# A change to a kernel

A Trainium2 kernel in raw Bass. Each change is traced through the code before it is run; then its result is given, and at the end why.

## The inputs

From the reference program:

~~~python
D_MODEL = 1024
BATCH = 1
SEQ = 1024
DEPTH = 2
HEAD_DIM = 32
SB_HEADS = 4
NSA_HEADS = 4
MOBA_HEADS = 4
Q_BLOCK = 128
SB_KTILE = 64
NSA_CMP_LEN = 32
NSA_CMP_STRIDE = 16
NSA_SEL_LEN = 64
NSA_TOP_N = 8
NSA_WINDOW = 512
MOBA_BLOCK = 256
MOBA_TOPK = 3
PEER_HEADS = 4
PEER_NKEYS = 128
PEER_N_EXPERTS = PEER_NKEYS * PEER_NKEYS
PEER_TOPK = 8
PEER_QDIM = 256
TOK_BLOCK = 128
N_BRANCHES = 3
SB_W = SB_HEADS * HEAD_DIM
NSA_W = NSA_HEADS * HEAD_DIM
MOBA_W = MOBA_HEADS * HEAD_DIM
IN_WIDTHS = (SB_W, SB_W, SB_W, NSA_W, HEAD_DIM, HEAD_DIM, HEAD_DIM, HEAD_DIM, HEAD_DIM, HEAD_DIM, 3 * NSA_HEADS, MOBA_W, HEAD_DIM, HEAD_DIM, N_BRANCHES * D_MODEL)
IN_WIDTH = sum(IN_WIDTHS)
DEEPNORM_ALPHA = (2.0 * DEPTH) ** 0.25
DEEPNORM_BETA = (8.0 * DEPTH) ** -0.25
LN_EPS = 1e-5
kernel_name = 'hybrid_sb_nsa_moba_peer_deepnorm'
_drawn_inputs = setup_inputs
def setup_inputs(seed: int = 0) -> dict:
    key = jax.random.key(seed)
    ks = jax.random.split(key, 20)
    L, D = DEPTH, D_MODEL
    nrm = lambda k, shape, s: s * jax.random.normal(k, shape, jnp.float32)
    return {
        'x': nrm(ks[0], (BATCH, SEQ, D), 1.0),
        'w_in': nrm(ks[1], (L, D, IN_WIDTH), D ** -0.5),
        'nsa_pe_k': nrm(ks[2], (L, NSA_CMP_LEN, HEAD_DIM), 0.02),
        'nsa_pe_v': nrm(ks[3], (L, NSA_CMP_LEN, HEAD_DIM), 0.02),
        'nsa_w_ck': nrm(ks[4], (L, NSA_CMP_LEN * HEAD_DIM, HEAD_DIM), (NSA_CMP_LEN * HEAD_DIM) ** -0.5),
        'nsa_w_cv': nrm(ks[5], (L, NSA_CMP_LEN * HEAD_DIM, HEAD_DIM), (NSA_CMP_LEN * HEAD_DIM) ** -0.5),
        'w_br_sb': nrm(ks[6], (L, SB_W, D), DEEPNORM_BETA * SB_W ** -0.5),
        'w_br_nsa': nrm(ks[7], (L, NSA_W, D), DEEPNORM_BETA * NSA_W ** -0.5),
        'w_br_moba': nrm(ks[8], (L, MOBA_W, D), DEEPNORM_BETA * MOBA_W ** -0.5),
        'w_out': nrm(ks[9], (L, D, D), DEEPNORM_BETA * D ** -0.5),
        'ln1_g': 1.0 + nrm(ks[10], (L, D), 0.01),
        'ln1_b': nrm(ks[11], (L, D), 0.01),
        'peer_wq': nrm(ks[12], (L, D, PEER_HEADS, PEER_QDIM), D ** -0.5),
        'peer_k1': nrm(ks[13], (L, PEER_HEADS, PEER_NKEYS, PEER_QDIM // 2), (PEER_QDIM // 2) ** -0.5),
        'peer_k2': nrm(ks[14], (L, PEER_HEADS, PEER_NKEYS, PEER_QDIM // 2), (PEER_QDIM // 2) ** -0.5),
        'peer_u': nrm(ks[15], (L, PEER_N_EXPERTS, D), D ** -0.5),
        'peer_v': nrm(ks[16], (L, PEER_N_EXPERTS, D), DEEPNORM_BETA * PEER_HEADS ** -0.5),
        'ln2_g': 1.0 + nrm(ks[17], (L, D), 0.01),
        'ln2_b': nrm(ks[18], (L, D), 0.01),
    }
def setup_inputs(seed=0):
    import zlib
    import numpy as np
    out = dict(_drawn_inputs(seed))
    spreads = {}
    factors = {'nsa_pe_k': 64.0, 'nsa_pe_v': 26.853, 'ln2_g': 9.409, 'ln2_b': 9.689}
    for name, (base, spread) in spreads.items():
        noise = np.random.default_rng([zlib.crc32(name.encode()), seed]).standard_normal(out[name].shape)
        drawn = base * np.exp(spread * noise) if base else spread * noise
        out[name] = __import__('jax').numpy.asarray(drawn.astype(out[name].dtype))
    for name, factor in factors.items():
        out[name] = (out[name] * factor).astype(out[name].dtype)
    return out
~~~

## The kernel

This version passes the check below. Parts that the changes do not touch are left out, as marked.

~~~python
from contextlib import ExitStack
import concourse.bass as bass
from concourse import mybir
F32 = mybir.dt.float32
BF16 = mybir.dt.bfloat16
I32 = mybir.dt.int32
U32 = mybir.dt.uint32
ALU = mybir.AluOpType
ACT = mybir.ActivationFunctionType
AX_X = mybir.AxisListType.X
P = 128
D = 1024
KC = D // P
SEQ = 1024
DEPTH = 2
HD = 32
NH = 4
CMP_STRIDE, CMP_LEN = 16, 32
NCMP = SEQ // CMP_STRIDE - 1
NSEL = SEQ // 64
NKEYS, TOPK, PH = 128, 8, 4
NEXP = PH * TOPK
# ... lines 23 to 29 left out
GT = 4
GW = GT * P
NG = DEPTH * SEQ // GW
TILES = SEQ // P
GATHER_SLOTS = 6
LATE_SLOTS = 9
ST = 2
NS = GT // ST
SECTIONS = [(g, s) for g in range(NG) for s in range(NS)]
SW = ST * P
ITEM = KC * 256
SLOT = 1024
RING = 4
GATES = 24
HALF_GATES = GATES // 2
PARTS = 4
CMP_W = KC * (2 * HD + 2)
PROJ = (2, 3, 4, 5, 1, 0)
PROJ_BANK = {2: 2, 3: 3, 4: 4, 5: 5, 1: 2, 0: 3}
C_ID, C_NTRI, C_NONE, C_PAST, C_BITS = 0, 128, 256, 384, 512
M_ID, M_NEG, M_KEEP, M_EDGE = 0, 128, 256, 384
# ... lines 51 to 60 left out
def constants():
# ... lines 62 to 87 left out
    c[R_BLOCK:R_BLOCK + NSEL, C_MH:C_MH + NH] = 1.0
    ka[R_POS, 0] = ka[64 + R_POS, 0] = ka[64 + R_POS, 1] = k - SEQ // 2
    ka[R_BLOCK:R_BLOCK + NSEL, 0] = k[None, :] // 64 == np.arange(NSEL)[:, None]
    c[64 + R_POS, C_KC:C_KC + 64] = CMP_STRIDE * np.arange(64) + CMP_LEN - 1 - SEQ // 2
    return c
UNITS = [(b, h) for h in range(NH) for b in ("win", "moba")] + [("slc", h) for h in range(NH)]
def row_chunks(u, i):
    if i < 4:
        return [(0, i + 1, 0)]
    if UNITS[u][0] == "win":
        return [(i - 4, 1, 0), (i - 3, 4, 128)]
    return [(0, i - 3, 0), (i - 3, 4, (i - 3) * P)]
def key_jobs(i):
# ... lines 101 to 136 stand in the diff
    out = [[("out", s, (k, part), 1.72) for part in range(PARTS)] for k in range(2 * ST)]
    return out[0] + out[1] + out[2] + [("mean", s, 0, 0.0)] + out[3][0:2] + [("norm", s, 0, 0.0)] + out[3][2:4] + [("mean", s, 1, 0.0)]
def query_steps(s, k):
    return [("query", s, (k, part), 1.72) for part in range(PARTS)]
def proj_steps(j):
    return [("proj", 0, (j, part), 1.72) for part in range(PARTS)]
def early_section():
    first = [("tanh", 0, 0, 0.0)] + [("gate", 0, (HALF_GATES, part), 0.0) for part in range(PARTS)]
    first += gate_steps(HALF_GATES + 1) + [("merge", 0, k, 1.5) for k in range(12)] + section_outs(0) + gate_steps(HALF_GATES + 2)
    second = [("norm", 0, 1, 0.0)] + gate_steps(HALF_GATES + 3)
    second += [("turn", 0, k, 1.5) for k in range(2 * ST)] + sum([query_steps(0, k) for k in range(4)], [])
    second += [("match", 0, k, 1.2) for k in range(2 * ST)] + [("route", 0, tt, 0.5) for tt in range(ST)]
    return first, second + sum([gate_steps(p) for p in range(HALF_GATES + 4, GATES)], [])
def head_steps(g):
    turns = [("hturn", 0, n, 1.5) for n in range(2 * GT)]
    proj = {j: proj_steps(j) for j in PROJ}
    vals = [("vals", 0, t, 3.3) for t in range(GT)]
    if g == 0:
        return turns + proj[2] + proj[3] + proj[4] + proj[5] + vals + proj[1] + proj[0]
    merge = [("merge", -1, k, 0.9) for k in range(12)]
    outs = section_outs(-1)
    norm = [("norm", -1, 1, 0.0)]
    turn = [("turn", -1, k, 1.5) for k in range(2 * ST)]
    query = [query_steps(-1, k) for k in range(4)]
    match = [("match", -1, k, 1.2) for k in range(2 * ST)]
    route = [("route", -1, tt, 0.5) for tt in range(ST)]
    steps = [("tanh", -1, 0, 0.0)]
    if g == NG:
        steps += merge + outs + turn[0:2] + norm + turn[2:4]
        return steps + sum(query, []) + match + route
    steps += turns[0:2]
    for n in range(6):
        steps += [merge[n], turns[2 + n]]
    steps += merge[6:8]
    for n in range(4):
        steps += [proj[2][n], merge[8 + n]]
# ... lines 173 to 206 stand in the diff
    out = []
    for g in range(NG + 1):
        if g > 0:
            out += [("br", 2 * g - 1, b) for b in (2, 1, 0)] + [("o", 2 * g - 1, n) for n in range(4, 8)]
        if g < NG:
            out += [("v", g, h) for h in range(2)] + [("a0", g, h) for h in range(2)] + [("gate", g, n) for n in GATES_FIRST]
            out += [("br", 2 * g, b) for b in (2, 1, 0)] + [("o", 2 * g, n) for n in range(8)]
            out += [("gate", g, n) for n in GATES_NEXT] + [("q", 2 * g, n) for n in range(8)] + [("k", 2 * g)]
            out += [("gate", g, n) for n in GATES_LAST]
# ... lines 216 to 218 left out
RING_AT = {item: n for n, item in enumerate(RING_ORDER)}
HEAD_KINDS = ("hturn", "proj", "vals", "squeeze")
SECTION_KINDS = ("tanh", "merge", "out", "mean", "norm", "turn", "query", "match", "route")
ROW_KINDS = ("zc", "score", "turn_c", "chosen", "shift")
def row_numbers():
    use, read, order, reads = {}, {}, [], 0
    for g in range(NG):
        for kind, t, a, _ in STEPS[g]:
            if kind in ROW_KINDS:
                key = (kind, GT * g + t, a)
                use[key] = len(order)
                order.append(key)
                if kind != "turn_c":
                    reads += 1
                    read[key] = reads
    return use, read, order
ROW_USE, ROW_READ, ROW_ORDER = row_numbers()
def pairs_before(T):
    return sum(len(key_jobs(n % TILES)) for n in range(T))
def sb_before(T):
    i = T % TILES
    return (T // TILES) * (TILES * (TILES + 1) // 2) + i * (i + 1) // 2
BLOCKS = [(sec, table, ST * s + tt) for sec, (g, s) in enumerate(SECTIONS)
          for table, tt in (("u", 0), ("u", 1), ("v", 0), ("v", 1))]
SECTION_STEPS = 2 * ST * NEXP
ALL_STEPS = SECTION_STEPS * len(SECTIONS)
def cost(half, what):
# ... lines 246 to 264 stand in the diff
            kind, s, a, _ = what
            pe, dve = cost(g % 2, what)
            sec = NS * g + s
            if kind == "tanh" and sec >= NS:
                nxt = max(nxt, SECTION_STEPS * (sec - NS + 1) + 19)
            if kind == "gate" and a == (GATES - 4, 0) and 0 < g < NG - 1:
                nxt = max(nxt, SECTION_STEPS * (NS * g - 1) + 19)
# ... lines 272 to 278 stand in the diff
                own, k = nxt // (NS * SECTION_STEPS), nxt % (NS * SECTION_STEPS)
                due = started
                if own + 1 < NG and routed:
                    due = max(due, routed[own] + SPREAD * k * (routed[own + 1] - routed[own]) / (NS * SECTION_STEPS))
                if own == NG - 1 or True:
                    due = max(due, landed)
                if max(busy, due) + EXPERT_US > now + ahead:
                    break
                busy = max(busy, due) + EXPERT_US
                landed = max(landed, due, busy - GATHER_SLOTS * ROW_US) + ROW_US
                nxt += 1
            now = max(now, busy - ahead)
            out[(g, n)] = range(lo, nxt)
            if kind == "route" and a == ST - 1:
                ready, started = SECTION_STEPS * (sec + 1), busy + 8.0
                if s == 0:
                    times.append(started)
                    if g == NG - 1:
# ... lines 297 to 302 stand in the diff
    SHARES, ROUTED = expert_shares(ROUTED)
def row_slots():
    slots, uses, before, count, latest = [], [], [], {}, {}
    for n in range(ALL_STEPS):
        if n < WIDE_FROM:
            k = n % GATHER_SLOTS
        else:
            k = (n - WIDE_FROM) % (GATHER_SLOTS + LATE_SLOTS)
            k = GATHER_SLOTS + k if k < LATE_SLOTS else (WIDE_FROM + k - LATE_SLOTS) % GATHER_SLOTS
        count[k] = count.get(k, 0) + 1
        slots.append(k)
        uses.append(count[k])
        before.append(latest.get(k, -1))
# ... lines 316 to 320 left out
def by_tensor(n):
# ... lines 322 to 331 left out
def first_and_last(b, tensor):
    own = [e for e in range(NEXP) if by_tensor(NEXP * b + e) == tensor]
# ... lines 334 to 336 left out
def hybrid_layers(nc, consts, x_in, w_attn_a, w_attn_b, w_cmp, pe_cmp, w_merge, w_out, ln1, w_query,
# ... lines 338 to 340 left out
    with ctx:
        def sb(name, shape, dt=F32):
# ... lines 343 to 348 left out
        rows = sb("rows", [P, GATHER_SLOTS, D])
# ... lines 350 to 353 left out
        KA = sb("KA", [P, 2, SEQ])
        KN = sb("KN", [P, 64])
        k_sb = sb("k_sb", [P, SEQ])
        q_heads = sb("q_heads", [P, 2, NH, P])
        vc = sb("vc", [64, HD])
        vals = sb("vals", [P, TILES, 236])
# ... lines 360 to 365 left out
        zc = sb("zc", [P, NH, 64])
# ... lines 367 to 385 left out
        parts = sb("parts", [P, 2, PH * 8], U32)
# ... lines 387 to 403 left out
        ck_sh = scratch[:, 1, 0:SEQ]
        cv_sh = scratch[:, 1, SEQ:2 * SEQ]
# ... lines 406 to 411 left out
        def bank(b):
            return ps[:, b, :]
# ... lines 414 to 436 left out
        masks = cst[:, C_BITS:C_BITS + 2 * P].bitcast(BF16)
# ... lines 438 to 470 left out
        early, later = scratch[:, 0, 0:ITEM], scratch[:, 0, ITEM:2 * ITEM]
# ... lines 472 to 492 left out
        def _(sp):
            def used(item):
# ... lines 495 to 507 left out
                else:
                    m, part = item[2] // PARTS, item[2] % PARTS
                    parts_done, done, twos = {"gate": (gate_part, gate_done, GATES // 2), "o": (out_part, out_done, 2),
# ... lines 511 to 513 left out
                    else:
                        sp.wait_ge(done, 2 * (twos * n + m) + 2)
            def chunks(w, lo, hi, width, h=None):
                c = slice(0, KC) if h is None else slice(KC // 2 * h, KC // 2 * (h + 1))
                return w[:, 0:KC * width].rearrange("p (c n) -> p c n", c=KC)[:, c, lo:hi]
            def load(*item):
                if item in RING_AT and RING_AT[item] >= RING:
                    used(RING_ORDER[RING_AT[item] - RING])
                view, landed, _ = home(item)
# ... lines 523 to 639 left out
        def _(pool):
# ... lines 641 to 657 left out
        def _(pe):
            pe.wait_ge(ident_landed, 16)
            def arrived(*item):
                view, landed, count = home(item)
                pe.wait_ge(landed, count)
# ... lines 663 to 673 left out
            def section(sec, kind, a):
# ... lines 675 to 677 left out
                if kind == "merge":
                    hf, b = a % 4 // 2, 2 - a // 4
                    if a == 0:
                        pe.wait_ge(oT_copied, GT * g + ST * (s_ + 1))
                        pe.wait_ge(gate_copied, GATES * g + (HALF_GATES + 2 if s_ == 0 else GATES))
# ... lines 683 to 685 left out
                    for n in range(2):
                        c = 2 * (a % 2) + n
                        mm = pe.matmul(piece(sec, kind, a)[:, SW * n:SW * (n + 1)], w[:, 512 * hf + P * c:512 * hf + P * (c + 1)], oT[:, b, toks],
                                       start=True, stop=True, skip_group_check=True)
                    mm.then_inc(merge_done, 1)
                elif kind == "out":
# ... lines 692 to 699 left out
                    for n in range(2):
                        c = 2 * part + n
                        mm = pe.matmul(piece(sec, kind, k), turned(0, c, t)[:, 0, :], w[:, 512 * n:512 * (n + 1)],
                                       start=(c == 0), stop=(c == KC - 1))
                    if part < 3 and k % ST == ST - 1:
                        mm.then_inc(out_part, 1)
                    if part == 3:
                        mm.then_inc(out_done, 1)
                elif kind == "turn":
# ... lines 709 to 711 left out
                    if a == 0 and s_ == 0:
                        pe.wait_ge(rows_read, ROW_READ[("shift", GT * g + GT - 1, 0)])
# ... lines 714 to 717 left out
                    for c in range(4):
                        kc = 4 * (a % 2) + c
                        mm = turn(piece(sec, kind, a)[:, P * c:P * (c + 1)], x1[:, t, P * kc:P * (kc + 1)])
                    mm.then_inc(x1_turned, 1)
                elif kind == "query":
# ... lines 723 to 729 left out
                    for c in range(2):
                        for n in range(2):
                            kc, lo = 2 * part + c, 512 * c + 256 * (k % 2) + P * n
                            mm = pe.matmul(piece(sec, kind, k)[:, SW * n:SW * (n + 1)], w[:, lo:lo + P],
                                           G[:, 1, s_, SW * kc:SW * (kc + 1)], start=(kc == 0 and n == 0), stop=(kc == KC - 1),
                                           skip_group_check=True)
                    if part < 3 and k % 2 == 1:
                        mm.then_inc(query_part, 1)
                    if part == 3:
                        mm.then_inc(query_done, 1)
                elif kind == "match":
# ... lines 741 to 746 left out
                    for c in range(4):
                        j = 4 * (a % 2) + c
                        mm = pe.matmul(piece(sec, kind, a)[:, P * c:P * (c + 1)], turned(2, j, t)[:, 0, :],
                                       w[:, P * j:P * (j + 1)], start=True, stop=True, skip_group_check=True)
                    mm.then_inc(scores_done, 1)
            def head(g, kind, a):
                half = g % 2
                if kind == "hturn":
# ... lines 755 to 762 left out
                    for c in range(4):
                        mm = turn(bank(a % 4)[:, P * c:P * (c + 1)], head_row(t)[:, P * (4 * hf + c):P * (4 * hf + c + 1)])
                    mm.then_inc(x_turned, 1)
                elif kind == "proj":
# ... lines 767 to 770 left out
                    if n >= 4 and part == 0:
                        pe.wait_ge(proj_copied, 6 * g + n - 3)
# ... lines 773 to 782 left out
                    for c in range(KC // PARTS * part, KC // PARTS * (part + 1)):
                        mm = pe.matmul(bank(PROJ_BANK[j])[0:cols.stop - cols.start, :], w[:, c - c0, cols], xT[:, c, :],
                                       start=(c == 0), stop=(c == KC - 1))
                    if part == PARTS - 1:
                        mm.then_inc(proj_done, 1)
                elif kind == "vals":
# ... lines 789 to 791 left out
                    for c in range(KC):
                        mm = pe.matmul(v_half(a), xT[:, c, P * a:P * (a + 1)], w[c // 4][:, c % 4, :],
                                       start=(c == 0), stop=(c == KC - 1), skip_group_check=True)
                    mm.then_inc(v_done, 1)
                elif kind == "squeeze":
                    pe.wait_ge(proj_copied, 6 * g + 6)
                    pe.wait_ge(v_copied, 2 * (g + 1))
                    nc_ = 31 if half == 0 else NCMP
                    pe.wait_ge(cmp_landed, 16 * (g + 1))
                    extra = last[:, KC * 160:]
                    wk_c = extra[:, 0:KC * HD].rearrange("p (c n) -> p c n", c=KC)
                    wv_c = extra[:, KC * HD:2 * KC * HD].rearrange("p (c n) -> p c n", c=KC)
                    pe_k = extra[:, 2 * KC * HD:2 * KC * HD + KC]
                    pe_v = extra[:, 2 * KC * HD + KC:2 * KC * HD + 2 * KC]
                    last_tok = CMP_STRIDE * (nc_ - 1) + 1
                    for c in range(KC):
                        pe.matmul(bank(0)[0:HD, 0:nc_], wk_c[:, c, :], ck_sh[:, 4 * c:4 * c + last_tok:CMP_STRIDE],
                                  start=(c == 0), stop=False)
                        mm = pe.matmul(bank(0)[0:HD, 0:nc_], wk_c[:, c, :], pe_k[:, c:c + 1].to_broadcast([P, nc_]),
                                       start=False, stop=(c == KC - 1))
                    mm.then_inc(cmp_done, 1)
                    for c in range(KC):
                        pe.matmul(bank(1)[0:nc_, 0:HD], cv_sh[:, 4 * c:4 * c + last_tok:CMP_STRIDE], wv_c[:, c, :],
                                  start=(c == 0), stop=False)
                        mm = pe.matmul(bank(1)[0:nc_, 0:HD], pe_v[:, c:c + 1].to_broadcast([P, nc_]), wv_c[:, c, :],
                                       start=False, stop=(c == KC - 1))
                    mm.then_inc(cmp_done, 1)
            for g in range(NG + 1):
                half = g % 2
                def row_bank(kind, T, a):
                    use = ROW_USE[(kind, T, a)]
                    if use >= 2:
                        before = ROW_ORDER[use - 2]
                        if before[0] == "turn_c":
                            pe.wait_ge(pc_copied, before[1] + 1)
                        else:
                            pe.wait_ge(rows_read, ROW_READ[before])
                    return bank(use % 2)
                for kind, t, a, _ in STEPS[g]:
# ... lines 831 to 835 left out
                    elif kind == "gate":
                        p, part = a
                        k = GATES * g + p
                        if part == 0:
# ... lines 840 to 845 left out
                            else:
                                pe.wait_ge(gate_copied, k - (p > HALF_GATES + 4))
                        w = (arrived if p % 2 == 0 else held)("gate", g, PARTS * (p // 2) + part)
                        for c in range(2):
                            for n in range(2):
                                kc, lo = 2 * part + c, 512 * c + 256 * (p % 2) + P * n
                                mm = pe.matmul(gate_bank(p)[:, SW * n:SW * (n + 1)], w[:, lo:lo + P],
                                               xT[:, kc, SW * (p // HALF_GATES):SW * (p // HALF_GATES + 1)],
                                               start=(kc == 0 and n == 0), stop=(kc == KC - 1), skip_group_check=True)
                        if part < PARTS - 1 and p % 2 == 1:
                            mm.then_inc(gate_part, 1)
                        if part == PARTS - 1:
                            mm.then_inc(gate_done, 1)
                    elif kind == "zc":
                        z = row_bank(kind, T, a)
                        if t == 0:
                            pe.wait_ge(cmp_copied, 2 * (g + 1))
                            pe.wait_ge(zeros_set, 2 + 2 * GT)
                            pe.wait_ge(const_landed, 16)
                        for h in range(NH):
                            mm = pe.matmul(z[:, 64 * h:64 * h + nct], QA[64:97, t, P * h:P * (h + 1)], KN[64:97, 0:nct],
                                           start=(h == 0), stop=True, skip_group_check=True)
                        mm.then_inc(rows_done, 1)
                    elif kind == "score":
                        u, c = a
                        branch, h = UNITS[u]
                        b0, nb, _ = row_chunks(u, i)[c]
                        z = row_bank(kind, T, a)
                        keys_ = slice(P * b0, P * (b0 + nb))
                        heads = slice(P * h, P * (h + 1))
                        if branch == "moba":
                            q, k = QA[0:33, t, heads], KA[0:33, 0, keys_]
                        elif branch == "win":
                            q, k = QA[64:97, t, heads], KA[64:97, 1, keys_]
                        elif i < 4:
                            q, k = QA[64:97, t, heads], KA[64:97, 0, keys_]
                        else:
                            pe.wait_ge(rows_read, ROW_READ[("chosen", T, 0)])
                            q, k = QA[64:113, t, heads], KA[64:113, 0, keys_]
                        pe.matmul(z[:, 0:nb * P], q, k, start=True, stop=True, skip_group_check=True).then_inc(rows_done, 1)
                    elif kind == "turn_c":
                        pe.wait_ge(zcn_ready, T + 1)
                        z = row_bank(kind, T, a)
                        for h in range(NH):
                            mm = turn(z[0:nct, P * h:P * (h + 1)], zcn[:, h, 0:nct])
                        mm.then_inc(rows_done, 1)
# ... lines 892 to 899 left out
                    elif kind == "cmp":
                        pe.wait_ge(pc_copied, T + 1)
                        pe.wait_ge(v_copied, 2 * (g + 1))
                        if T > 0:
                            pe.wait_ge(oT_copied, T)
                        for h in range(NH):
                            pe.matmul(bank(7)[HD * h:HD * (h + 1), P:2 * P], vc[0:nct, :], pc_T[0:nct, P * h:P * (h + 1)],
                                      start=True, stop=False, skip_group_check=True)
                    elif kind == "keys":
                        jobs = key_jobs(i)[a]
                        N = pairs_before(T) + a
# ... lines 911 to 930 stand in the diff
                        pe.wait_ge(weights_ready, N + 1)
                        for n, (branch, b) in enumerate(jobs[a]):
                            col, vcol = {"moba": (2 * P, 192), "slc": (P, 128), "win": (P, 160)}[branch]
                            for h in range(NH):
                                mm = pe.matmul(bank(7)[HD * h:HD * (h + 1), col:col + P], vals[:, b, vcol:vcol + HD],
                                               PT[N % 2][:, 512 * n + P * h:512 * n + P * (h + 1)],
                                               start=False, stop=(a == len(jobs) - 1), skip_group_check=True)
                        mm.then_inc(values_done, 1)
                    elif kind == "stick":
                        M = sb_before(T) + a
                        if M >= 2:
                            pe.wait_ge(sb_w, M - 1)
                        if a == 0:
                            pe.wait_ge(v_copied, 2 * (g + 1))
                            pe.wait_ge(q_spread, T + 1)
                        pe.matmul(bank(4 + M % 2), k_sb[:, P * (i - a):P * (i - a + 1)],
                                  q_heads[:, T % 2, :, :].rearrange("p h n -> p (h n)"),
                                  start=True, stop=True, skip_group_check=True).then_inc(zsb_done, 1)
                    elif kind == "suffix":
                        M = sb_before(T) + a
                        z = bank(4 + M % 2)
                        pe.wait_ge(sp_ready, M + 1)
                        if a == 0:
                            pe.matmul(z.rearrange("p (h q) -> p h q", h=NH), masks[:, M_ID:M_ID + P],
                                      masks[:, M_NEG:M_NEG + P].unsqueeze(1).to_broadcast([P, NH, P]),
                                      start=False, stop=True, skip_group_check=True)
                        if a == 1:
                            pe.matmul(z, cst[:, C_NONE:C_NONE + P], spb[(M - 1) % 2],
                                      start=False, stop=True, skip_group_check=True)
# ... lines 960 to 963 left out
                        pe.matmul(z, cst[:, C_NTRI:C_NTRI + P], spb[M % 2],
                                  start=False, stop=True, skip_group_check=True).then_inc(sb_summed, 1)
                    elif kind == "sticks":
                        M = sb_before(T) + a
                        pe.wait_ge(sb_w, M + 1)
                        for h in range(NH):
                            mm = pe.matmul(bank(7)[HD * h:HD * (h + 1), 0:P], vals[:, i - a, HD * h:HD * (h + 1)],
                                           wb[M % 2][:, P * h:P * (h + 1)], start=False, stop=(a == i),
                                           skip_group_check=True)
                        mm.then_inc(sb_pv, 1)
                    elif kind in SECTION_KINDS:
                        section(NS * g + t, kind, a)
            for n in SUM_STEPS:
# ... lines 977 to 982 left out
                for hf in range(2):
                    mm = pe.matmul(summed(b, hf), diag(te - 1), row_slot(n)[:, 512 * hf:512 * (hf + 1)],
                                   start=(e == first_and_last(b, True)[0]), stop=(e == first_and_last(b, True)[1]))
                mm.then_inc(rows_summed, 1)
        @block.scalar
        def _(act):
# ... lines 989 to 994 left out
            act.dma_start(cst[:, P:], consts[:, P:C_END]).then_inc(const_landed, 16)
            act.dma_start(KA[:, :, :], consts[:, C_KA:C_KC].rearrange("p (b n) -> p b n", b=2)).then_inc(keys_landed, 16)
            act.dma_start(KN[:, :], consts[:, C_KC:C_ALL]).then_inc(keys_landed, 16)
            nc.scalar.preload_act_table_set("natural_log_exp_and_others")
            act.wait_ge(const_landed, 16)
            act.wait_ge(zeros_set, 2)
# ... lines 1001 to 1044 left out
            def section(sec, kind, a):
                g, s_ = SECTIONS[sec]
                toks = section_columns(sec)
                if kind == "tanh":
                    nc.scalar.preload_act_table_set("exp_and_others")
                    act.wait_ge(gate_copied, GATES * g + (HALF_GATES if s_ == 0 else GATES))
# ... lines 1051 to 1064 left out
                elif kind == "query" and a[1] == 3:
                    k = a[0]
                    act.wait_ge(query_done, 4 * sec + k + 1)
                    nc.scalar.copy(G[:, 2, s_, 2 * SW * k:2 * SW * (k + 1)], piece(sec, kind, k)).then_inc(query_copied, 1)
# ... lines 1069 to 1073 left out
            def head(g, kind, a):
                half = g % 2
                g0 = GW * half
                if kind == "hturn":
                    t, hf = a // 2, a % 2
                    act.wait_ge(x_turned, 8 * g + a + 1)
                    nc.scalar.copy(xT[:, 4 * hf:4 * hf + 4, P * t:P * (t + 1)],
                                   bank(a % 4).rearrange("p (c n) -> p c n", c=4)).then_inc(xT_copied, 1)
                elif kind == "proj" and a[1] == PARTS - 1:
# ... lines 1083 to 1104 left out
                    else:
                        nc.scalar.copy(KA[64:96, 0, g0:g0 + GW], src[64:96, :])
                        nc.scalar.copy(KA[64:96, 1, g0:g0 + GW], src[96:128, :])
                        if half == 0:
                            nc.scalar.copy(c_kept, src[0:2 * HD, :]).then_inc(kept, 1)
                        for r in range(NH):
                            dst = slice(HD * r, HD * (r + 1))
                            lost = r if half == 0 else 0
                            nc.scalar.copy(ck_sh[dst, g0 + lost - r:g0 + GW - r], src[0:32, lost:])
                            ins = nc.scalar.copy(cv_sh[dst, g0 + lost - r:g0 + GW - r], src[32:64, lost:])
                    ins.then_inc(proj_copied, 1)
                elif kind == "vals" and a % 2 == 1:
                    act.wait_ge(v_done, GT * g + a + 1)
                    nc.scalar.copy(vals[:, GT * half + a - 1:GT * half + a + 1, :],
                                   bank(a // 2).rearrange("p (t n) -> p t n", t=2)[:, :, 0:236]).then_inc(v_copied, 1)
                    if a == GT - 1:
                        act.wait_ge(v_copied, 2 * (g + 1))
                        after(nc.scalar.activation(gate_l[:, :, :], vals[:, GT * half:GT * half + GT, 224:236], ACT.Abs))
                        after(nc.scalar.activation(gate_l[:, :, :], gate_l[:, :, :], ACT.Exp, scale=-1.0))
                        nc.scalar.activation(gate_l[:, :, :], gate_l[:, :, :], ACT.Ln, bias=1.0).then_inc(gate_log, 1)
                elif kind == "squeeze":
                    nc_ = 31 if half == 0 else NCMP
                    act.wait_ge(cmp_done, 2 * g + 1)
                    nc.scalar.copy(KN[64:96, 0:nc_], bank(0)[0:HD, 0:nc_]).then_inc(cmp_copied, 1)
                    act.wait_ge(cmp_done, 2 * g + 2)
                    nc.scalar.copy(vc[0:nc_, :], bank(1)[0:nc_, 0:HD]).then_inc(cmp_copied, 1)
            for g in range(NG + 1):
                half = g % 2
                for n, (kind, t, a, _) in enumerate(STEPS[g]):
                    T = GT * g + t
                    i = T % TILES
                    nct = 8 * i + 7
                    if kind in HEAD_KINDS:
                        head(g, kind, a)
                    elif kind == "gate":
                        p, part = a
                        if part == PARTS - 1:
                            act.wait_ge(gate_done, GATES * g + p + 1)
                            if p == HALF_GATES:
                                act.wait_ge(idx_ready, GT * g)
                            b, kc = p % HALF_GATES // 4, 2 * (p % 4)
                            nc.scalar.copy(G[:, b, p // HALF_GATES, SW * kc:SW * (kc + 2)], gate_bank(p)).then_inc(gate_copied, 1)
                    elif kind == "zc":
# ... lines 1148 to 1155 left out
                    elif kind == "score":
                        u, c = a
                        chunks = row_chunks(u, i)
                        if c == len(chunks) - 1:
                            branch, h = UNITS[u]
# ... lines 1161 to 1165 left out
                    elif kind == "turn_c":
# ... lines 1167 to 1170 left out
                        nc.scalar.copy(pc_T[0:nct, :], bank(use % 2)[0:nct, :]).then_inc(pc_copied, 1)
# ... lines 1172 to 1174 left out
                    elif kind == "keys":
                        N = pairs_before(T) + a
                        w = 512 * len(key_jobs(i)[a])
                        act.wait_ge(keys_done, N + 1)
                        if N >= 2:
                            act.wait_ge(values_done, N - 1)
                        nc.scalar.activation(PT[N % 2][:, 0:w], pair(2)[:, 0:w], ACT.Exp, scale=-1.0).then_inc(weights_ready, 1)
# ... lines 1182 to 1195 left out
                    elif kind == "suffix":
# ... lines 1197 to 1200 left out
                        nc.scalar.activation(wb[M % 2], bank(4 + M % 2), ACT.Exp).then_inc(sb_w, 1)
                    elif kind == "done":
                        act.wait_ge(sb_pv, sb_before(T + 1))
                        act.wait_ge(values_done, pairs_before(T + 1))
# ... lines 1205 to 1215 left out
        def _(dve):
# ... lines 1217 to 1222 left out
            dve.wait_ge(const_landed, 16)
            v.memset(q_heads[:, :, :, :], 0.0).then_inc(zeros_set, 1)
            v.memset(aug[:, :], 0.0).then_inc(zeros_set, 1)
            dve.wait_ge(zeros_set, 2)
            for row in (R_POS, 64 + R_POS):
                v.memset(aug[:, row:row + 1], 1.0)
                for t in range(GT):
                    v.tensor_copy(QA[row:row + 1, t, :].rearrange("p (h q) -> p h q", h=NH),
                                  cst[row:row + 1, C_MH:C_MH + NH].unsqueeze(2).to_broadcast([1, NH, P])).then_inc(zeros_set, 1)
# ... lines 1232 to 1241 left out
            def norm_end(row, m_, done, n, gb):
                dve.wait_ge(done, n)
# ... lines 1244 to 1351 left out
            def route(T):
# ... lines 1353 to 1356 left out
                dve.wait_ge(values_done, pairs_before(GT * g + GT - 1) + 1)
# ... lines 1358 to 1450 left out
            for g in range(NG + 1):
                half = g % 2
# ... lines 1453 to 1474 left out
                for n, (kind, t, a, _) in enumerate(STEPS[g]):
# ... lines 1476 to 1492 left out
                    elif kind == "score":
                        u, c = a
                        branch, h = UNITS[u]
                        chunks = row_chunks(u, i)
                        b0, nb, at = chunks[c]
# ... lines 1498 to 1508 left out
                        if len(chunks) == 1:
                            first, least = 1e20, negm[:, col:col + 1]
                        elif c == 0:
                            first, least = 1e20, part_m[:, u % 2:u % 2 + 1]
                        else:
                            dve.wait_ge(rows_read, ROW_READ[(kind, T, (u, 0))])
                            first, least = part_m[:, u % 2:u % 2 + 1], negm[:, col:col + 1]
# ... lines 1516 to 1545 left out
def kernel(**inputs):
# ... lines 1547 to 1561 left out
    merge = []
# ... lines 1563 to 1566 left out
    halves = lambda m: np.stack([slices(m[:, :, 0:512]), slices(m[:, :, 512:1024])], axis=1)
# ... lines 1568 to 1590 left out
~~~

## The check

Each version is built for the chip and then run in the instruction-level simulator with its race detector on. The run must end, and the outputs must be finite and agree with the reference within bounds. A version can fail by a data race, a semaphore race, a deadlock, NaN or inf, wrong values, a read of memory that it has not written, or a refusal by the build. The simulator fills memory that was never written with NaN and refuses most reads of bytes that still belong to an earlier tile.

## Change 1, to the kernel above

~~~diff
--- before.py
+++ after.py
@@ -101,36 +101,36 @@
     jobs = [[("moba", b), ("slc", b)] for b in range(i + 1)]
     near = [("win", b) for b in range(max(0, i - 4), i + 1)]
     return jobs + [near[n:n + 2] for n in range(0, len(near), 2)]
-def row_steps(t, i):
-    steps = [("zc", t, 0, 0.6)]
-    for u in range(len(UNITS)):
-        for c, (b0, nb, _) in enumerate(row_chunks(u, i)):
-            steps.append(("score", t, (u, c), 0.25 + 0.15 * nb))
-        if u == 1:
-            steps.append(("weigh", t, 0, 0.0))
-        if u == 4:
-            steps.append(("turn_c", t, 0, 1.0))
-        if u == 6 and i >= 4:
-            steps.append(("chosen", t, 0, 0.3))
-    return steps + [("log_sum", t, 0, 0.3), ("shift", t, 0, 0.3)]
-def key_steps(t, i):
-    jobs = key_jobs(i)
-    steps = [("cmp", t, 0, 0.6)]
-    for p, pair_ in enumerate(jobs):
-        masked = sum(b == i or (br == "win" and b == i - 4) for br, b in pair_)
-        steps.append(("keys", t, p, 0.9 * len(pair_) + 0.4 * masked))
-        if p >= 1:
-            steps.append(("values", t, p - 1, 1.8))
-    return steps + [("values", t, len(jobs) - 1, 1.8)]
-def stick_steps(t, i):
-    steps = [("spread", t, 0, 0.0)] + [("stick", t, m, 0.9) for m in range(min(2, i + 1))] + [("soft", t, 0, 2.0)]
+def key_parts(i, p):
+    pair_ = key_jobs(i)[p]
+    halves = 1 if len(pair_) == 1 or pair_[0][0] != pair_[1][0] else 2
+    return halves, masked_jobs(i, p)
+def masked_jobs(i, p):
+    return [(n, b == i) for n, (br, b) in enumerate(key_jobs(i)[p]) if b == i or (br == "win" and b == i - 4)]
+def row_cycles(t, i):
+    def score(u, c):
+        return ("score", t, (u, c), 0.21 * row_chunks(u, i)[c][1] if u % 2 == 0 or u >= 8 else 0.02)
+    zc = ([("zc", t, 0, 0.5)], [], [])
+    pairs, chosen = [], []
+    for h in range(NH):
+        chunks = range(len(row_chunks(2 * h, i)))
+        pairs.append(([score(u, c) for c in chunks for u in (2 * h, 2 * h + 1)], [], []))
+    slc = [[score(u, c) for c in range(len(row_chunks(u, i)))] for u in range(8, 12)]
+    slc = [(a, [], []) for a in (slc if i >= 4 else [slc[0] + slc[1], slc[2] + slc[3]])]
+    order = pairs[0:2] + [zc] + pairs[2:] if t == 0 else [zc] + pairs
+    at = 2 if t == 0 else 1
+    order[at][1].append(("weigh", t, 0, 0.0))
+    order[at + 1][2].append(("turn_c", t, 0, 0.4))
+    if i >= 4:
+        order[4][2].append(("chosen", t, 0, 0.2))
+    return order + slc + [([], [("log_sum", t, 0, 0.0)], [("shift", t, 0, 0.2)])]
+def stick_cycles(t, i):
+    def stick(m):
+        return [("stick", t, m, 0.86)] if m <= i else []
+    out = [([("spread", t, 0, 0.0)] + stick(0) + stick(1), [("soft", t, 0, 0.0)], [])]
     for m in range(i + 1):
-        steps.append(("suffix", t, m, 1.8))
-        if m + 2 <= i:
-            steps.append(("stick", t, m + 2, 0.9))
-        if m >= 1:
-            steps.append(("sticks", t, m - 1, 0.9))
-    return steps + [("sticks", t, i, 0.9)]
+        out.append(([("suffix", t, m, 1.72 if m else 1.1)], stick(m + 2), [("sticks", t, m, 0.25)]))
+    return out
 def gate_steps(p):
     return [("gate", 0, (p, part), 1.72) for part in range(PARTS)]
 def section_outs(s):
@@ -173,34 +173,65 @@
     steps += proj[3][0:2] + outs + proj[3][2:4] + turn[0:2] + norm + proj[4] + turn[2:4] + proj[5]
     steps += sum(query, []) + vals[0:1] + match[0:2] + vals[1:2] + match[2:4] + vals[2:4] + route[0:1] + proj[1] + route[1:2] + proj[0]
     return steps
+def shared_bank(before, step):
+    if before is None or step[0] != before[0]:
+        return False
+    return step[0] == "merge" or step[0] in ("gate", "out", "query") and step[2][0] != before[2][0]
+def full_array(fill, early, late):
+    gaps = [x for x in range(1, len(fill)) if shared_bank(fill[x - 1], fill[x])]
+    x = gaps[0] if gaps else min(1, len(fill))
+    y = gaps[-1] if len(gaps) > 1 else len(fill)
+    return fill[:x] + early + fill[x:y] + late + fill[y:]
+def phase_steps(g, phase, fill):
+    half = g % 2
+    i, t = GT * half + phase - 1, phase - 1
+    rows = row_cycles(phase, i + 1) if phase < GT else []
+    jobs = key_jobs(i) if phase > 0 else []
+    first = 1 if i == 0 else 0
+    count = max(len(rows), len(jobs) + first)
+    narrow = [[] for _ in range(count)]
+    keys = {first + p * (count - first) // len(jobs): p for p in range(len(jobs))}
+    sticks = {}
+    if phase > 0:
+        groups = stick_cycles(t, i)
+        at = sorted(keys)
+        sticks = {at[r * len(at) // len(groups)]: groups[r] for r in range(len(groups))}
+    whole, done, out = sum(st[3] for st in fill), 0.0, []
+    fills = [[] for _ in range(count)]
+    for st in fill:
+        fills[min(count - 1, int(count * done / whole))].append(st)
+        done += st[3]
+    for c in range(count):
+        score, later, ends = rows[c] if c < len(rows) else ([], [], [])
+        key, values = [], []
+        if c in keys:
+            p = keys[c]
+            halves, masked = key_parts(i, p)
+            key, values = [("keys", t, p, 0.86 * halves)], [("values", t, p, 0.43)]
+            if p == 0:
+                values = [("cmp", t, 0, 0.3)] + values
+        if c + 1 in keys and masked_jobs(i, keys[c + 1]):
+            ends = ends + [("mask", t, keys[c + 1], 0.22 * len(masked_jobs(i, keys[c + 1])))]
+        parts = len(score) // 2 if i >= 3 else 0
+        out += score[:parts] + key + score[parts:] + later
+        early, late, weighted = sticks.get(c, ([], [], []))
+        out += full_array(fills[c], early, late) + ends + values + weighted
+    return out
 def steps_of(g):
     out = head_steps(g)
     if g == NG:
         return out
-    half = g % 2
     share = [0, 5, 9, 12]
     for phase in range(GT + 1):
-        streams = []
         if phase < 3:
-            streams.append((0.0, sum([gate_steps(p) for p in range(share[phase], share[phase + 1])], []), 1.0))
+            fill = sum([gate_steps(p) for p in range(share[phase], share[phase + 1])], [])
         else:
-            streams.append((0.0, early_section()[phase - 3], 0.95))
+            fill = early_section()[phase - 3]
+        if phase == 0:
+            fill = [("squeeze", 0, 0, 3.0)] + fill
+        out += phase_steps(g, phase, fill)
         if phase > 0:
-            i = GT * half + phase - 1
-            streams += [(0.0, key_steps(phase - 1, i), 1.0), (0.0, stick_steps(phase - 1, i), 1.0)]
-        if phase == 0:
-            streams += [(0.1, [("squeeze", 0, 0, 3.0)], 0.1), (.35, row_steps(phase, GT * half + phase), .65)]
-        elif phase < GT:
-            streams.append((0.0, row_steps(phase, GT * half + phase), 0.85))
-        placed = []
-        for n, (begin, steps, span) in enumerate(streams):
-            whole, at = sum(st[3] for st in steps), 0.0
-            for k, st in enumerate(steps):
-                placed.append((begin + span * at / whole, n, k, st))
-                at += st[3]
-        out += [st for _, _, _, st in sorted(placed, key=lambda a: a[:3])]
-        if phase > 0:
-            out.append(("done", phase - 1, 0, 0.5))
+            out.append(("done", phase - 1, 0, 0.3))
     return out
 STEPS = [steps_of(g) for g in range(NG + 1)]
 def ring_order():
@@ -246,19 +277,20 @@
     step, t, a, w = what
     i = GT * half + t
     if step == "score":
-        nb = row_chunks(a[0], i)[a[1]][1]
-        return (0.21 * nb, 0.3 + 0.11 * nb)
+        return (w, 0.3 + 0.11 * row_chunks(a[0], i)[a[1]][1])
     if step == "merge":
         return (0.86, 1.8 if a in (5, 7, 9, 11) else 0.7)
     if step == "out":
         return (1.72, 0.7 if a[1] == 3 else 0.0)
-    return {"gate": (1.72, 0.0), "hturn": (1.5, 0.0), "proj": (1.72, 0.0), "vals": (3.3, 0.0), "squeeze": (3.0, 0.3), "zc": (0.5, 1.2), "weigh": (0.0, 1.2 if i < 4 else 4.0), "turn_c": (0.5, 0.0),
-            "chosen": (0.3, 0.8), "log_sum": (0.0, 0.9), "shift": (0.3, 1.5), "cmp": (0.3, 0.0), "keys": (w, 0.0),
-            "values": (0.65, 0.0), "stick": (0.86, 0.0), "soft": (0.0, 2.0), "suffix": (1.72, 1.4), "sticks": (0.25, 0.0),
+    return {"gate": (1.72, 0.0), "hturn": (1.5, 0.0), "proj": (1.72, 0.0), "vals": (3.3, 0.0), "squeeze": (3.0, 0.3), "zc": (0.5, 1.2), "weigh": (0.0, 1.2 if i < 4 else 4.0), "turn_c": (0.4, 0.0),
+            "chosen": (0.2, 0.8), "log_sum": (0.0, 0.9), "shift": (0.2, 1.5), "cmp": (0.3, 0.0), "keys": (w, 0.0), "mask": (w, 0.0),
+            "values": (0.43, 0.0), "stick": (0.86, 0.0), "soft": (0.0, 2.0), "suffix": (w, 1.4), "sticks": (0.25, 0.0),
             "spread": (0.0, 0.0), "done": (0.3, 0.0), "tanh": (0.0, 0.0), "mean": (0.0, 3.2), "norm": (0.0, 2.5),
             "turn": (1.5, 0.0), "query": (1.72, 0.0), "match": (1.2, 0.0), "route": (0.0, 9.0)}[step]
+SHAPES = {"zc": 64, "score": 64, "keys": 64, "cmp": 32, "values": 32, "sticks": 32}
 def expert_shares(routed):
     out, times, now, busy, nxt, ready, started, ahead, late, landed = {}, [], 0.0, 0.0, 0, 0, 0.0, EXPERT_AHEAD, False, 0.0
+    shape = 128
     for g in range(NG + 1):
         for n, what in enumerate(STEPS[g]):
             lo = nxt
@@ -272,7 +304,9 @@
             busy = max(busy, now) + dve + EXPERT_US * (nxt - lo)
             if kind == "tanh":
                 late = s == 0
-            now += (.78 if kind in HEAD_KINDS or s < 0 else 1.12 if not late else 1.0 if g % 2 else 1.1) * pe
+            now += (.78 if kind in HEAD_KINDS or s < 0 else STEADY) * pe
+            if pe > 0.0 and SHAPES.get(kind, 128) != shape:
+                shape, now = SHAPES.get(kind, 128), now + CHANGE
             if kind in ("tanh", "turn") and s < 0:
                 ahead = 1.0 if g == NG else TIGHT_AHEAD if kind == "tanh" else EXPERT_AHEAD
             while nxt < ready:
@@ -297,6 +331,7 @@
                         ahead = 1.0
     out["rest"] = range(nxt, ALL_STEPS)
     return out, times
+STEADY, CHANGE = 1.02, 0.2
 EXPERT_US, EXPERT_AHEAD, TIGHT_AHEAD = 1.33, 3.0, -0.5
 SPREAD, ROUTED, ROW_US = .8, [], 1.9
 for _ in range(3):
@@ -911,20 +946,24 @@
                         pe.wait_ge(rows_read, ROW_READ[("shift", T, 0)])
                         if N >= 1:
                             pe.wait_ge(weights_ready, N)
+                        masked = [n for n, _ in masked_jobs(i, a)]
                         for n, (branch, b) in enumerate(jobs):
                             keys_ = slice(P * b, P * (b + 1))
                             if branch == "moba":
                                 k, q = KA[0:64, 0, keys_], QA[0:64, t, :]
                             else:
                                 k, q = KA[64:128, branch == "win", keys_], QA[64:128, t, :]
-                            mm = pe.matmul(bank(2 + n), k, q, start=True, stop=True, skip_group_check=True)
-                        for n, (branch, b) in enumerate(jobs):
-                            if b == i or (branch == "win" and b == i - 4):
-                                mask = M_KEEP if b == i else M_EDGE
-                                mm = pe.matmul(bank(2 + n).rearrange("p (h q) -> p h q", h=NH), masks[:, M_ID:M_ID + P],
-                                               masks[:, mask:mask + P].unsqueeze(1).to_broadcast([P, NH, P]),
-                                               start=False, stop=True, skip_group_check=True)
+                            mm = pe.matmul(bank(2 + n), k, q, start=n not in masked, stop=True, skip_group_check=True)
                         mm.then_inc(keys_done, 1)
+                    elif kind == "mask":
+                        N = pairs_before(T) + a
+                        if N >= 1:
+                            pe.wait_ge(weights_ready, N)
+                        for n, own in masked_jobs(i, a):
+                            mask = M_KEEP if own else M_EDGE
+                            pe.matmul(bank(2 + n).rearrange("p (h q) -> p h q", h=NH), masks[:, M_ID:M_ID + P],
+                                      masks[:, mask:mask + P].unsqueeze(1).to_broadcast([P, NH, P]),
+                                      start=True, stop=False, skip_group_check=True)
                     elif kind == "values":
                         jobs = key_jobs(i)
                         N = pairs_before(T) + a
~~~

### Trace

1. The diff, in order.
 - `row_steps`, `key_steps` and `stick_steps` become `row_cycles`, `stick_cycles`, `key_parts` and `masked_jobs`. For `t == 0` the order is `pairs[0:2] + [zc] + pairs[2:]`, so scores come before `zc` (banks 0 and 1 through `row_bank`).
 - New `shared_bank`, `full_array` and `phase_steps`; `steps_of` makes `fill = [("squeeze", 0, 0, 3.0)] + fill` in phase 0.
 - `cost`, `SHAPES`, `shape` and `now`: the model that spreads expert work over steps.
 - PE `keys`: masked banks now use `start=False`. A new `mask` step writes banks 2 and 3 first, with `start=True, stop=False`, and waits `weights_ready`.

2. Helpers. `row_cycles(0, 0)` has `zc`, four pairs, two slc groups and one last cycle, so `count` is 8 in phase 0 of g = 0. The `weigh` step sits in `order[2]`, which is `zc`, and `turn_c` ends the next cycle. For i >= 4 `chosen` ends `order[4]`, before the slc scores. The row order is therefore consistent. `fills` keeps the order of `fill`, since `done` only grows.

3. Keys placement. `keys = {first + p * (count - first) // len(jobs): p}` gives distinct cycles if `count - first >= len(jobs)`, which `max` ensures. For i = 0 the jobs are [moba0, slc0] and [win0], `first` is 1, so `keys[1] = 0` and its mask ends cycle 0. For i = 1 and later, p = 0 has b = 0 in moba/slc, which is not masked, so no mask is lost at cycle 0. The question of a lost mask closes here.

4. Mask against the previous keys. Does `mask` for N overwrite banks 2 and 3 while ScalarE still exponentiates N-1? It waits `pe.wait_ge(weights_ready, N)`, and the activation that increments it is the one that reads `pair(2)`. Keys N-1 was issued earlier in PE order. Closed by that wait. For N = 0 there is no wait, but `squeeze` already waited `proj_copied, 6 * g + 6`, so banks 2 and 3 were copied out.

5. Accumulation. The mask matmul covers all 128 partitions and 512 columns of `bank(2 + n)` with `start=True`. The keys matmul follows with `start=False` on the same span, so it adds. The Trainium skill's PSUM page states that matmuls start and complete in program order and that a matmul without the first flag adds where the bit is set. An unmasked job has `start=n not in masked` true. Where the mask is zero the sum is unchanged. This closes for values.

6. Other engines meet kind `mask`. The printed `cost` has an entry for it. The printed chains of ScalarE and VectorE name kinds with `elif`; whether any has a catch-all lies in omitted lines. The step needs no work there.

7. Phase 0 order, g = 0. `phase_steps(0, 0, fill)`: i = -1, so `parts` is 0. Cycle 0 emits `out += score[:parts] + key + score[parts:] + later`: scores (u=0, c=0) and (u=1, c=0). Only then comes `full_array(fills[0], [], [])`, whose first element is `squeeze`. So PE issues two scores, then `squeeze`. In the old text `squeeze` began at 0.1 and rows at .35, so it was issued ahead of every row step.

8. Question: what guards banks 0 and 1 between those scores and `squeeze`? The first scores have uses 0 and 1, so `row_bank` returns `bank(0)` and `bank(1)`; each ends in `.then_inc(rows_done, 1)` and is read by VectorE, which counts `rows_read`. The `squeeze` branch is printed whole; its waits are `proj_copied, 6 * g + 6`, `v_copied, 2 * (g + 1)` and `cmp_landed, 16 * (g + 1)`. None concerns `rows_read`. It then writes `bank(0)[0:HD, 0:nc_]` with `start=(c == 0)`, and `bank(1)[0:nc_, 0:HD]`. VectorE's read of score 0 is unordered with that write, on the same bank and quadrant. The Trainium skill says of PSUM that such TensorE writes against VectorE reads are not arbitrated and need semaphores. The suspicion stands.

9. The other side of `squeeze`: cycle 1 holds scores u = 2 and 3, uses 2 and 3, again banks 0 and 1. `row_bank` waits only `rows_read` of uses 0 and 1. ScalarE's copies `KN[64:96, 0:nc_]` from `bank(0)` and `vc` from `bank(1)` increment `cmp_copied`, and PE waits that only in `zc`, now in cycle 2. So the cycle-1 scores can overwrite banks 0 and 1 while ScalarE still has to read the compressed keys and values. A second unordered pair.

10. Operands of the early scores. They read `QA[0:33, t, heads]` and `KA[0:33, 0, keys_]`. The score branch is printed whole and has no `proj_copied` wait for this unit. The `proj` step waits only `proj_copied, 6 * g + n - 3` for n = 4 and 5, at most 6g + 2. The waits that formerly preceded scores, `proj_copied` 6g + 6 in `squeeze`, and `zeros_set, 2 + 2 * GT` with `const_landed` in `zc`, now come after them. Writes by ScalarE to KA rows and by VectorE to QA position rows are thus not ordered by any printed wait; waits in the omitted `vals` lines could cover part of this. The bank findings do not depend on it.

11. Later groups: g = 1 has i = 3 and `parts = len(score) // 2`, yet no keys in phase 0. All scores of cycle 0 still precede `squeeze`, four of them on banks 0 and 1 (T = 4 has one chunk for win and two only where i > 4, so at least two). The same pairs arise again.

12. Weighing. The mask rewrite closes through `weights_ready`. The phase 0 reordering leaves the `squeeze` writes of banks 0 and 1 unordered with VectorE's score reads, and the next scores unordered with ScalarE's copies. Both hold on every schedule because no printed semaphore links them, and they come early in g = 0. Wrong values or an unwritten read could follow, but the race detector should meet the access pair first. The forecast is a data race.

Verdict before the run: it fails with a data race (chance of passing: 4 in 100).

### Result

The version failed with a data race.

~~~text
RaceCondition: Single-core race (core 0)
READ(KA) without proper synchronization with prior op WRITE(KA) which is Activation instruction #22, but this READ is only synchronized with Activation instructions through #20.
Prior Instruction I-12485 : ACT TensorCopy out=[dt.float32@KA_set+132096:[[2048, 32], [1, 512]]] in=[dt.float32@ps_set+395264:[[4096, 32], [1, 512]]] 
Current Instruction I-5046 :  PE Matmult out=[dt.float32@ps_set:[[4096, 128], [1, 128]]] in=[dt.float32@KA_set+132096:[[2048, 33], [1, 128]], dt.float32@QA_set+131072:[[2048, 33], [1, 128]]] start_tensor_calc=True stop_tensor_calc=True tile_size=(64, 128) tile_position=(64, 0)  update:S[rows_done]++1
~~~

## Trying a fix

Step 10 found it. The PE Matmult I-5046 is the first "win" score: 132096 = 64 * 2048 + 1024 is `KA[64:97, 1, 0:128]`. It is ordered only through Activation #20, while copy #22 writes `KA[64:96, 1, ...]` from bank 4, partition 96 (`proj` 4).

~~~diff
--- before.py
+++ after.py
@@ -118,6 +118,6 @@
     slc = [[score(u, c) for c in range(len(row_chunks(u, i)))] for u in range(8, 12)]
     slc = [(a, [], []) for a in (slc if i >= 4 else [slc[0] + slc[1], slc[2] + slc[3]])]
-    order = pairs[0:2] + [zc] + pairs[2:] if t == 0 else [zc] + pairs
-    at = 2 if t == 0 else 1
+    order = [zc] + pairs
+    at = 1
     order[at][1].append(("weigh", t, 0, 0.0))
     order[at + 1][2].append(("turn_c", t, 0, 0.4))
@@ -229,5 +229,5 @@
             fill = early_section()[phase - 3]
         if phase == 0:
-            fill = [("squeeze", 0, 0, 3.0)] + fill
+            out.append(("squeeze", 0, 0, 3.0))
         out += phase_steps(g, phase, fill)
         if phase > 0:
~~~

`squeeze` now precedes all row steps, so its `proj_copied` wait covers ScalarE's writes to KA and QA. `zc` then waits `cmp_copied`, `zeros_set` and `const_landed` before any score, which closes the pairs of steps 8 and 9 too. Cycle counts and the mask placement stay. The new order of `keys`, `mask` and early section steps never ran this far, and omitted waits may hide a second fault; this weighs most. Chance of passing: 66 in 100.

The patched version passed the check.

The pass confirms that these orders clear the reported read and show no second fault to the check; the patched version was not run on a chip. The patch cures the fault but adds more order than needed: it gives up the change's place for `zc` behind two pairs of scores. The first scores of each group now wait for `squeeze` and the `cmp_copied` copies. They do not read what these write, but once `squeeze` is ahead of them they need the wait on `cmp_copied`, since they overwrite banks 0 and 1, which the copies read. That wait and the one on `zeros_set` could stand before the first score without moving `zc`. Neither hunk was tested alone.

## Why change 1 failed

An engine's read must be ordered after another engine's compute write, as by a wait, direct or through other engines, for an increment on that write or on a later compute instruction of that engine. The KA copy carries none itself; its group ends with `ins.then_inc(proj_copied, 1)`, and ScalarE's queue is strict FIFO. Before the change, the wait in `squeeze`, issued ahead of every row step, covered this. The rule comes from the message, the missing wait from the code.

A run on a chip could go wrong: the Trainium skill's overview calls unsynchronised access to the same memory a real hazard, so PE may read stale KA (not run).

The trace in hindsight. The outcome was reached chiefly by another pair: steps 8 and 9 put the weight on banks 0 and 1. Step 10 names the real one, ScalarE's KA rows, but hedged on omitted `vals` lines; the result settles that doubt. Step 7, the order of scores and `squeeze`, decided it.
Step 10, "They read `QA[0:33, t, heads]`", is false for u = 0, a "win" unit reading `QA[64:97, t, heads]` and `KA[64:97, 1, keys_]`.
Step 11, "two only where i > 4", is false: `row_chunks` gives one chunk only for i < 4, so i = 4 gives two per unit, four scores.
Step 6 rested on omitted lines. The bank pairs were never reported by a run; the patched version lacks them, with `squeeze` ahead of every row step of its group and `zc`, which waits on `cmp_copied`, ahead of every score.

To carry over. When a reordering moves steps ahead of another step on the same engine, list the waits of the step that used to come first, and check that each moved step's operands and banks are still covered by some wait at or before its new place, its own or an earlier one.
